# A change to a kernel

A Trainium2 kernel in raw Bass. Each change is traced through the code before it is run; then its result is given, and at the end why.

## The inputs

From the reference program:

~~~python
D_MODEL = 1024
BATCH = 1
SEQ = 2048
DEPTH = 1
DEC_BATCH = 8
DEC_SEQ = 16
PAST_LEN = 512
CHUNK = 64
HEAD_DIM = 64
N_FOX_HEADS = 8
FOX_WIDTH = N_FOX_HEADS * HEAD_DIM
SSM_CH_PER_GROUP = 16
SSM_GROUPS = 16
SSM_WIDTH = SSM_GROUPS * SSM_CH_PER_GROUP
SSM_STATE = 64
N_MEM_HEADS = 4
MEM_WIDTH = N_MEM_HEADS * HEAD_DIM
N_MEM = 256
MIX_WIDTH = FOX_WIDTH + SSM_WIDTH + MEM_WIDTH
Q_BLOCK = 128
EPS = 1e-6
IN_SIZES = (FOX_WIDTH, FOX_WIDTH, FOX_WIDTH, FOX_WIDTH, N_FOX_HEADS, SSM_WIDTH, SSM_WIDTH, MEM_WIDTH, MEM_WIDTH)
IN_COLS = 4 * FOX_WIDTH + N_FOX_HEADS + 2 * SSM_WIDTH + 2 * MEM_WIDTH
kernel_name = "hybrid_fox_s5_memory_stream_step"
~~~

The reference program's inputs, by name, type and shape:

~~~text
x_prompt: float32 [1, 2048, 1024]
x_sample: float32 [8, 16, 1024]
mem_prompt: float32 [1, 256, 1024]
cache_fox_k: float32 [1, 8, 512, 8, 64]
cache_fox_v: float32 [1, 8, 512, 8, 64]
cache_fox_logf: float32 [1, 8, 512, 8]
state_ssm_re: float32 [1, 8, 16, 64]
state_ssm_im: float32 [1, 8, 16, 64]
cache_mem_k: float32 [1, 8, 256, 4, 64]
cache_mem_v: float32 [1, 8, 256, 4, 64]
norm_g: float32 [1, 1024]
w_in: float32 [1, 1024, 3080]
b_forget: float32 [1, 8]
fox_q_norm: float32 [1, 64]
fox_k_norm: float32 [1, 64]
ssm_a_re: float32 [1, 16, 64]
ssm_a_im: float32 [1, 16, 64]
ssm_log_dt: float32 [1, 16]
ssm_b_re: float32 [1, 16, 64, 16]
ssm_b_im: float32 [1, 16, 64, 16]
ssm_c_re: float32 [1, 16, 16, 64]
ssm_c_im: float32 [1, 16, 16, 64]
ssm_d: float32 [1, 16, 16]
w_glu: float32 [1, 256, 256]
b_glu: float32 [1, 256]
mem_norm: float32 [1, 1024]
w_mem_kv: float32 [1, 1024, 512]
mem_q_norm: float32 [1, 64]
mem_k_norm: float32 [1, 64]
w_out: float32 [1, 1024, 1024]
~~~

## The kernel

This version passes the check below. Parts that the changes do not touch are left out, as marked.

~~~python
from contextlib import ExitStack
import numpy as np
import concourse.bass as bass
from concourse import mybir
P = 128
D_MODEL = 1024
KC = D_MODEL // P
SEQ = 2048
DEC_BATCH = 8
DEC_SEQ = 16
TOKENS = SEQ + DEC_BATCH * DEC_SEQ
TILES = TOKENS // P
PROMPT_TILES = SEQ // P
PAST = 512
HD = 64
FOX_HEADS = 8
FOX = FOX_HEADS * HD
GROUPS = 16
CH = 16
SSM = GROUPS * CH
STATE = 64
MEM_HEADS = 4
MEM = MEM_HEADS * HD
N_MEM = 256
EPS = 1e-6
MASKED = -1e30
C_FQ, C_FK, C_FV, C_FG = 0, FOX, 2 * FOX, 3 * FOX
C_FF = 4 * FOX
C_SU = C_FF + FOX_HEADS
C_SG = C_SU + SSM
C_MQ = C_SG + SSM
C_MG = C_MQ + MEM
C_END = C_MG + MEM
# ... lines 34 to 36 left out
ALU = mybir.AluOpType
ACT = mybir.ActivationFunctionType
AX = mybir.AxisListType
class Place:
    def __init__(self, nc, stack, prefix):
        self.nc, self.stack, self.prefix, self.sems = nc, stack, prefix, []
        stack.callback(self.clear)
    def clear(self):
        if self.sems:
            self.nc.clear_and_free_semaphores(self.sems)
            self.nc.all_engine_barrier()
    def sb(self, name, shape, dt=F32):
        return self.stack.enter_context(self.nc.sbuf_tensor(f"{self.prefix}_{name}", shape, dt))
    def ps(self, name, shape, dt=F32):
        return self.stack.enter_context(self.nc.psum_tensor(f"{self.prefix}_{name}", shape, dt))
    def sem(self, name):
        self.sems.append(self.nc.alloc_semaphore(name=f"{self.prefix}_{name}"))
        return self.sems[-1]
def fl(ap):
    return ap.bitcast(F32)
def hold(eng, sem, value, s_held):
    eng.wait_ge(sem, value)
    eng.sem_inc(s_held, 1)
# ... lines 60 to 79 left out
    def __init__(self, kind, n, nat=None, last=None, gain=None, scale=1.0, scratch=None, bias=None):
        self.kind, self.n, self.nat, self.last = kind, n, nat, last
        self.gain, self.scale, self.scratch, self.bias = gain, scale, scratch, bias
        self.heads = n // HD
def project(nc, K, name, sources, w_runs, w_dram, gain_dram, groups, schedule, banks_turned):
# ... lines 85 to 88 left out
    KT = banks_turned
    with ExitStack() as stack:
        a = Place(nc, stack, name)
        wh, wl = a.sb("wh", [P, KC, ncols], F32R), a.sb("wl", [P, KC, ncols], F32R)
        RAW = 3
# ... lines 94 to 154 left out
        def rows(t):
            if isinstance(t, int) and t >= sources[0][1]:
                return sources[1][0]
            return sources[0][0][bass.ts(t, P), :]
        def tiles(eng, body):
            for t in range(2):
                body(t, t)
            if looped:
                with eng.Fori(1, looped // 2) as i:
                    for u in range(2):
                        body(i * 2 + u, u)
            for t in range(max(looped, 2), ntiles):
                body(t, t % 2)
        def last_tile(t):
            return isinstance(t, int) and t == ntiles - 1
        def bank(t, k):
            return k % 2 if KT % 2 == 0 else (t * KT + k) % 2
        def turned_pieces(g):
            return [p for p in groups[g] if p.kind in ("heads", "turned")]
        block = stack.enter_context(nc.Block())
        @block.sync
        def _(sp):
# ... lines 177 to 197 left out
            def body(t, u):
# ... lines 199 to 202 left out
                for step in schedule:
                    if step[0] == "G":
                        for p in groups[step[1]]:
                            if p.nat:
                                sp.wait_ge(p.s_stage, t + 1)
                                sp.dma_start(p.nat(t), p.stage[:, u, :]).then_inc(p.s_out[u], 16)
                            if p.last is not None and last_tile(t):
                                sp.wait_ge(p.s_stage, t + 1)
                                sp.dma_start(p.last, p.stage[:, u, :]).then_inc(p.s_out[u], 16)
# ... lines 212 to 228 left out
        def _(pe):
            def turn_x(t, u):
                pe.wait_ge(s_x[u], (t - u) * 8 + 16)
                pe.wait_ge(s_xtl, t * 2)
                for h in range(2):
                    for c in range(4):
                        at = (4 * h + c) * P
                        last = nc.tensor.transpose(xt_ps[h][:, c, :], x[:, u, at:at + P], K.ident[:, :])
                    last.then_inc(s_xt, 1)
            def products_as_weights_come():
                for c in range(KC):
                    pe.wait_ge(s_wl, c + 1)
                    at = 0
                    for g, pieces in enumerate(groups):
                        n = sum(p.n for p in pieces)
                        for k, (xs, ws) in enumerate(((xth, wh), (xtl, wh), (xth, wl))):
                            last = nc.tensor.matmul(g_ps[g][:, 0:n], xs[:, 0, c, :], ws[:, c, at:at + n],
                                                    start=(c == 0 and k == 0), stop=(c == KC - 1 and k == 2))
                        if c == KC - 1:
                            last.then_inc(s_g[g], 1)
                        at += n
            first_product = next(step for step in schedule if step[0] == "G")
            def body(t, u):
                for step in schedule:
                    if step[0] == "X" and not last_tile(t):
                        turn_x(t + 1, 1 - u)
                    if step[0] == "G":
# ... lines 256 to 258 left out
                        pe.wait_ge(s_xtl, (t + 1) * 2)
                        if isinstance(t, int) and t == 0:
                            if step == first_product:
                                products_as_weights_come()
# ... lines 263 to 265 left out
                        for c in range(KC):
                            for k, (xs, ws) in enumerate(((xth, wh), (xtl, wh), (xth, wl))):
                                last = nc.tensor.matmul(g_ps[g][:, 0:n], xs[:, u, c, :], ws[:, c, at:at + n],
                                                        start=(c == 0 and k == 0), stop=(c == KC - 1 and k == 2))
                        last.then_inc(s_g[g], 1)
                    if step[0] == "T":
# ... lines 272 to 292 left out
        def _(act):
            act.sem_inc(s_tev, 1)
            def split_x(t, u):
                for h in range(2):
                    act.wait_ge(s_xt, t * 2 + h + 1)
                    nc.scalar.activation(xth[:, u, 4 * h:4 * h + 4, :], xt_ps[h][:, :, :], ACT.Copy).then_inc(s_xth, 1)
                act.wait_ge(s_x[u], (t - u) * 8 + 16)
                act.wait_ge(s_ssq, t)
                nc.scalar.activation(squares[:, :], x[:, u, :], ACT.Square, accum_out=ssq[:, u:u + 1]).then_inc(s_ssq, 1)
# ... lines 302 to 306 left out
            def body(t, u):
                for step in schedule:
                    if step[0] == "X" and not last_tile(t):
                        split_x(t + 1, 1 - u)
                    if step[0] == "G":
# ... lines 312 to 360 left out
        def _(dve):
            def split_x(t, u):
                for h in range(2):
                    dve.wait_ge(s_xth, t * 2 + h + 1)
                    nc.vector.tensor_tensor(xtl[:, u, 4 * h:4 * h + 4, :], xt_ps[h][:, :, :],
                                            fl(xth[:, u, 4 * h:4 * h + 4, :]), ALU.subtract).then_inc(s_xtl, 1)
# ... lines 367 to 392 left out
            def body(t, u):
                for step in schedule:
                    if step[0] == "X" and not last_tile(t):
                        split_x(t + 1, 1 - u)
                    if step[0] == "H":
# ... lines 398 to 438 left out
        def _(pool):
            heads = [p for ps in groups for p in ps if p.kind == "heads"]
            per_tile = 2 + 2 * len(heads)
            def row_rms(t, u, base):
                hold(pool, s_ssq, t + 1, s_held_pool)
                nc.gpsimd.tensor_scalar(var[:, 0:1], ssq[:, u:u + 1], 1.0 / D_MODEL, EPS, ALU.mult,
                                        ALU.add).then_inc(s_pool, 1)
                pool.wait_ge(s_pool, base + 1)
                nc.gpsimd.tensor_tensor(rstd[:, u:u + 1], var[:, 0:1], K.neghalf[:, 0:1], ALU.pow).then_inc(s_pool, 1)
                hold(pool, s_pool, base + 2, s_held_pool)
                nc.gpsimd.tensor_scalar(half[:, u:u + 1], rstd[:, u:u + 1], 0.5, None, ALU.mult).then_inc(s_rstd, 1)
            def body(t, u):
                n = 0
                for step in schedule:
                    base = t * per_tile + 2 + n
                    if step[0] == "X" and not last_tile(t):
                        for s in sum(dve_reads, []):
                            pool.wait_ge(s, t)
# ... lines 457 to 476 left out
def decay_phase(nc, K, D):
    NG = TILES * FOX_HEADS
    with ExitStack() as stack:
# ... lines 480 to 493 left out
        C = FOX_HEADS
        NS = DEC_BATCH * C
# ... lines 496 to 516 left out
        def _(pool):
            nc.gpsimd.memset(ones[:, :], 1.0).then_inc(s_ones, 1)
        @block.scalar
        def _(act):
            act.wait_ge(s_abs, 1)
            nc.scalar.activation(e[:, :], ab[:, :], ACT.Exp, scale=-1.0).then_inc(s_e, 1)
            act.wait_ge(s_e, 1)
            nc.scalar.activation(ab[:, :], e[:, :], ACT.Ln, bias=K.one[:, 0:1]).then_inc(s_ln, 1)
            act.wait_ge(s_sum, 1)
            nc.scalar.activation(hi[:, :], csum[:, :], ACT.Copy).then_inc(s_hi, 1)
# ... lines 527 to 549 left out
        def _(pe):
            pe.wait_ge(s_lf, 1)
            for i in range(4):
                for j in range(4):
                    last = nc.tensor.transpose(ps[i][0:C, j, :], lf[:, (4 * i + j) * C:(4 * i + j + 1) * C],
                                               K.ident[:, :])
                last.then_inc(s_t, 1)
            pe.wait_ge(s_cache, 16 * (PAST // P))
            for k in range(PAST // P):
                last = nc.tensor.transpose(ps[4][0:NS, k, :], cache[:, k, :, :].rearrange("p b h -> p (b h)"),
                                           K.ident[:, :])
            last.then_inc(s_t, 1)
def ssm_phase(nc, K, D, I, O):
    L = 16
    PAIRS = GROUPS // 2
    NB = SEQ // L
    NBS = NB + DEC_BATCH
    J = TOKENS // 8
    PAD = 7 * CH
    LEVELS = NB.bit_length() - 1
    NS = PAIRS * DEC_BATCH
# ... lines 571 to 573 left out
    ROUND = 12582912.0
    RE, IM = 0, 1
    with ExitStack() as stack:
# ... lines 577 to 600 left out
        before = a.sb("before", [P, 2, PAIRS, NBS])
# ... lines 602 to 611 left out
        NA, NLOAD = 2 + 2, 1 + 2 + 2 * PAIRS + 1 + 2 * PAIRS + 2
        CHUNK = GROUPS // 4 * J
        block = stack.enter_context(nc.Block())
        def ys(k):
            return u[:, 4 * k:4 * k + 4, :].rearrange("p g j -> p (g j)")
        @block.sync
        def _(sp):
            def load(dst, src, sem=None):
                sp.dma_start(dst, src).then_inc(sem or s_load, 16)
# ... lines 621 to 698 left out
        def _(dve):
            steps = [0]
            def do(ins):
                steps[0] += 1
                ins.then_inc(s_dve, 1)
                dve.wait_ge(s_dve, steps[0])
            V = nc.vector
            def mul(o, x, y):
                do(V.tensor_tensor(o, x, y, ALU.mult))
            def cmul(o_re, o_im, x_re, x_im, y_re, y_im, p, q):
                mul(p, x_re, y_re)
                mul(q, x_im, y_im)
                do(V.tensor_tensor(o_re, p, q, ALU.subtract))
                mul(p, x_re, y_im)
                mul(q, x_im, y_re)
                do(V.tensor_tensor(o_im, p, q, ALU.add))
# ... lines 715 to 743 left out
            def by_pair(x):
                return x.rearrange("p (g q) -> p g q", g=PAIRS)
# ... lines 746 to 850 left out
        def _(pe):
            T = nc.tensor
            pe.wait_ge(s_load, 16 * NLOAD)
            for k in range(2):
                last = T.transpose(ps[7][:, k * P:(k + 1) * P], craw[:, k, :], K.ident[:, :])
            last.then_inc(s_ct, 1)
            for k in range(2):
                last = T.transpose(ps[6][:, k * NS:(k + 1) * NS], hraw[:, k, :], K.ident[0:NS, 0:NS])
            last.then_inc(s_h0, 1)
            pe.wait_ge(s_wb, 1)
            for g in range(PAIRS):
                if g >= 2:
                    pe.wait_ge(s_mats, g - 1)
                for b in range(2):
                    for r in (RE, IM):
                        at = (2 * b + r) * P
                        last = T.transpose(ps[g % 2][:, at:at + P],
                                           wb[:, r, g, 8 * b:8 * b + 8, :].rearrange("p s q -> p (s q)"), K.ident[:, :])
                last.then_inc(s_wbt, 1)
            pe.wait_ge(s_bc, 1)
            for k in range(PAIRS):
                if k >= 2:
                    pe.wait_ge(s_kread, 2 * (k - 1))
                for r in range(2):
                    rows = slice(r * STATE, (r + 1) * STATE)
                    for c in (RE, IM):
                        last = T.matmul(ps[2 + 2 * r + k % 2][0:CH, 0:L * CH], bbar[rows, c, k, :],
                                        ca[rows, c, k, 0:L, :].rearrange("p t q -> p (t q)"),
                                        start=c == RE, stop=c == IM)
                last.then_inc(s_kern, 1)
            pe.wait_ge(s_kread, 2 * PAIRS)
            pe.wait_ge(s_uin, 16 * 8)
            pe.wait_ge(s_mats, PAIRS)
            for g in range(PAIRS):
                if g >= 2:
                    pe.wait_ge(s_dread, g - 1)
                for r in range(2):
                    for c in (RE, IM):
                        for b in range(2):
                            last = T.matmul(ps[2 + g % 2][r * STATE:(r + 1) * STATE, c * NBS:(c + 1) * NBS],
                                            wbt[:, g, b, c, r * STATE:(r + 1) * STATE],
                                            u[:, 2 * g + r, :].rearrange("p (c b) -> p b c", b=2)[:, b, :],
                                            start=b == 0, stop=b == 1)
                last.then_inc(s_drive, 1)
            pe.wait_ge(s_toep, 16 * 8)
            pe.wait_ge(s_before, 1)
            for g in range(GROUPS):
                if g >= 4:
                    pe.wait_ge(s_yread, g - 3)
                rows = slice(g % 2 * STATE, (g % 2 + 1) * STATE)
                halves = u[:, g, :].rearrange("p (c b) -> p b c", b=2)
                for b in range(2):
                    out = ps[g % 4][:, b * NBS:(b + 1) * NBS]
                    for k in range(b + 1):
                        T.matmul(out, toep[:, g, (b - k) * P:(b - k + 1) * P], halves[:, k, :], start=k == 0, stop=False)
                    for c in (RE, IM):
                        last = T.matmul(out, ca[rows, c, g // 2, 1 + 8 * b:9 + 8 * b, :].rearrange("p t q -> p (t q)"),
                                        before[rows, c, g // 2, :], start=False, stop=c == IM)
                last.then_inc(s_y, 1)
            for k in range(2):
                T.transpose(ps[4][0:PAIRS, k * P:(k + 1) * P], end_p[:, k, :], K.ident[:, :])
                last = T.transpose(ps[5][0:NS, k * P:(k + 1) * P], end_s[:, k, :], K.ident[:, :])
            last.then_inc(s_ends, 1)
            pe.wait_ge(s_yt, 16 * 2)
            for n in range(16):
                m, s = n // 8, n % 8
                if n >= 2:
                    pe.wait_ge(s_gtanh, n - 1)
                for c in range(2):
                    last = T.matmul(ps[n % 2][:, 0:J], wglu[:, c, m * P:(m + 1) * P], K.su[:, c, s, :],
                                    start=c == 0, stop=c == 1)
                last.then_inc(s_glu, 1)
class Block512:
    def __init__(self, h, kind, b, out):
        self.h, self.kind, self.b, self.out = h, kind, b, out
        fox = kind == "fox"
        self.key_blocks = 4 * (b + 1) if fox else N_MEM // P
        self.groups = []
        for r in range(4):
            keys = (4 * b + r + 1) * P if fox else N_MEM
            self.groups += [(r, k0, min(512, keys - k0)) for k0 in range(0, keys, 512)]
        self.tops = len(self.groups) // 4
    def first_query(self, k):
        return max(0, k - 4 * self.b) * P if self.kind == "fox" else 0
    def diagonal(self, k):
        return self.kind == "fox" and k >= 4 * self.b
LEAD = 4
LAG = 1
def attention_schedule(blocks):
    steps = [(s, k) for s, b in enumerate(blocks) for k in range(b.key_blocks)]
    start = [steps.index((s, 0)) for s in range(len(blocks))]
    todo = [(s, n) for s, b in enumerate(blocks) for n in range(len(b.groups))]
    width = [blocks[s].groups[n][2] for s, n in todo]
    total = [sum(len(b.groups) for b in blocks[:s + 1]) for s in range(len(blocks))]
    order, done, rows = [], 0, 0
    def maximum():
        nonlocal done
        s, n = todo[done]
        order.append(("max", s, n))
        done += 1
    def turn_rows():
        nonlocal rows
        while rows < len(blocks) and total[rows] <= done:
            order.append(("row", rows))
            rows += 1
    def value(v):
        if steps[v][1] == 0 and steps[v][0] % (len(blocks) // 2) == 0:
            order.append(("split", steps[v][0]))
        order.append(("value",) + steps[v])
        if v + 1 == len(steps) or steps[v + 1][1] == 0:
            order.append(("copy", steps[v][0]))
        if v and steps[v][1] == 0:
            order.append(("turn", steps[v][0] - 1))
    while done < total[0]:
        maximum()
    turn_rows()
    for g in range(2):
        order.append(("keys",) + steps[g])
    order.append(("low",) + steps[0])
    debt = 0
    for g in range(len(steps)):
        debt += max((sum(width[done:total[s]]) - debt) / (max(start[s] - LEAD, g) - g + 1)
                    for s in range(len(blocks))) if done < len(todo) else 0
        ready = rows < len(blocks) and total[rows] <= done
        if ready and g + 2 < len(steps) and steps[g + 2][0] == rows and steps[g + 2][1] == 0:
            turn_rows()
            ready = False
        if g + 2 < len(steps):
            order.append(("keys",) + steps[g + 2])
        if ready:
            turn_rows()
        must = max([total[s] for s in range(len(blocks)) if start[s] - LEAD <= g], default=0)
        while done < len(todo) and (done < must or debt >= width[done]):
            debt = max(0, debt - width[done])
            maximum()
        if g - LAG >= 2 and steps[g - LAG - 1][1] == 0:
            order.append(("norm", steps[g - LAG - 2][0]))
        if g + 1 < len(steps):
            order.append(("low",) + steps[g + 1])
        if g >= LAG:
            value(g - LAG)
    for v in range(len(steps) - LAG, len(steps)):
        value(v)
    last = len(blocks) - 1
    return order + [("turn", last), ("norm", last)]
def prompt_attention(nc, K, D):
    NPAIR = FOX_HEADS // 2
    MQ = SEQ // 2
    PB = 8
    blocks = [Block512(h, kind, b, out) for h in range(2) for kind, b, out in
              (("fox", 0, 0), ("fox", 1, 1), ("mem", 0, 4), ("fox", 2, 2), ("mem", 1, 5), ("fox", 3, 3))]
    order = attention_schedule(blocks)
    BLOCKS, HALF = len(blocks), len(blocks) // 2
    numbers = {e: m for m, e in enumerate(e for e in order if e[0] in ("max", "row"))}
    NMAX = len(numbers)
    STEPS = sum(b.key_blocks for b in blocks)
    step0 = [sum(b.key_blocks for b in blocks[:s]) for s in range(BLOCKS)]
    assert NMAX % 2 == 0 and STEPS % PB == 0
    ROW_C, ROW_MAX = HD, 96
    with ExitStack() as stack:
        a = Place(nc, stack, "attn")
        qa = [a.sb(f"qa{h}", [P, SEQ], F32R) for h in range(2)]
        qb = [a.sb(f"qb{h}", [ROW_MAX + 1, SEQ], F32R) for h in range(2)]
        ka = [a.sb(f"ka{h}", [P, SEQ], F32R) for h in range(2)]
        kb = [a.sb(f"kb{h}", [ROW_MAX + 1, SEQ], F32R) for h in range(2)]
        v = [a.sb(f"v{h}", [P, PROMPT_TILES, HD + 1]) for h in range(2)]
        mqa = [a.sb(f"mqa{h}", [P, MQ], F32R) for h in range(2)]
        mqb = [a.sb(f"mqb{h}", [HD + 1, MQ], F32R) for h in range(2)]
        mka = [a.sb(f"mka{h}", [P, N_MEM], F32R) for h in range(2)]
        mkb = [a.sb(f"mkb{h}", [HD + 1, N_MEM], F32R) for h in range(2)]
        mv = [a.sb(f"mv{h}", [P, N_MEM // P, HD + 1]) for h in range(2)]
        vh, vl = ([a.sb(f"{k}{h}", [P, PROMPT_TILES, HD + 1], F32R) for h in range(2)] for k in ("vh", "vl"))
        mvh, mvl = ([a.sb(f"{k}{h}", [P, N_MEM // P, HD + 1], F32R) for h in range(2)] for k in ("mvh", "mvl"))
# ... lines 1024 to 1026 left out
        rden = a.sb("rden", [P, 2, 4])
        out = a.sb("out", [P, 2, HALF, 4, HD])
        turned = a.sb("turned", [HD + 1, 512])
        m_ps = [a.ps(f"sm{i}", [P, 512]) for i in range(2)]
# ... lines 1031 to 1040 left out
        LOADS, VLOADS, STORES, FILLS = 6, 7, 2, 6
        block = stack.enter_context(nc.Block())
        def own(i, n, each):
            return i * each + (max(n, 0) + 1)
        @block.sync
        def _(sp):
            with sp.Fori(0, NPAIR) as i:
                for h in range(2):
                    head = i * 2 + h
                    def load(dst, src):
                        sp.dma_start(dst, src).then_inc(s_load[h], 16)
                    def vload(dst, src):
                        sp.dma_start(dst, src).then_inc(s_vload[h], 16)
                    def row(x, lo, hi):
                        return x[bass.ds(head, 1), lo:hi, 0:SEQ].rearrange("o p t -> (o p) t")
                    def mem_row(x, lo, hi, at, n):
                        return x[bass.ds(i, 1), lo:hi, at:at + n].rearrange("o p t -> (o p) t")
                    sp.wait_ge(s_norm, i * BLOCKS + (1 + h * HALF))
                    load(fl(qa[h][:, :]), row(D.q, 0, P))
                    load(fl(ka[h][0:HD, :]), row(D.k, 0, HD))
# ... lines 1061 to 1073 left out
        def _(pe):
            for s in (s_keys, s_value, s_max, s_back):
                pe.sem_inc(s, 1)
            with pe.Fori(0, NPAIR) as i:
                for what, s, *n in order:
# ... lines 1079 to 1081 left out
                    if what == "max":
                        r, k0, width = b.groups[n[0]]
                        m = numbers[what, s, n[0]]
                        bank, q = m_ps[m % 2], slice(q0 + r * P, q0 + (r + 1) * P)
                        if n[0] == 0 and s % HALF == 0:
                            pe.wait_ge(s_fill[h], FILLS)
                            pe.wait_ge(s_load[h], (i + 1) * (16 * LOADS))
                        if n[0] == 0 and s % HALF == 2:
                            pe.wait_ge(s_vload[h], (i + 1) * (16 * VLOADS))
                        pe.wait_ge(s_top, own(i, m - 1, NMAX))
# ... lines 1092 to 1094 left out
                                nc.tensor.matmul(bank[:, width - P:width], K.identb[:, :], K.causal[:, :],
                                                 start=False, stop=False)
                            nc.tensor.matmul(bank[:, 0:width], qb[h][0:ROW_C + 2, q], kb[h][0:ROW_C + 2, k0:k0 + width],
                                             start=False, stop=True).then_inc(s_max, 1)
                        else:
                            nc.tensor.matmul(bank[:, 0:width], mqa[h][:, q], mka[h][:, 0:width], start=True, stop=False)
                            nc.tensor.matmul(bank[:, 0:width], mqb[h][0:HD, q], mkb[h][0:HD, 0:width],
                                             start=False, stop=True).then_inc(s_max, 1)
                    if what == "row":
                        m = numbers[what, s]
                        pe.wait_ge(s_negmax, own(i, s + 1, BLOCKS))
                        pe.wait_ge(s_top, own(i, m - 1, NMAX))
                        for r in range(4):
                            last = nc.tensor.transpose(m_ps[m % 2][0:1, r * P:(r + 1) * P], negmax[:, s % 2, r:r + 1],
                                                       K.ident[:, :])
                        last.then_inc(s_max, 1)
                    if what == "keys":
                        k, g = n[0], step0[s] + n[0]
                        at = b.first_query(k)
                        bank, keys, q = k_ps[g % 3], slice(k * P, (k + 1) * P), slice(q0 + at, q0 + 512)
                        if k == 0:
                            pe.wait_ge(s_top, own(i, numbers["row", s] + 1, NMAX))
                        pe.wait_ge(s_exp, own(i, 2 * (g - 2), 2 * STEPS))
                        if fox:
                            nc.tensor.matmul(bank[:, at:512], ka[h][:, keys], qa[h][:, q], start=True, stop=False)
                            if b.diagonal(k):
                                nc.tensor.matmul(bank[:, at:at + P], K.causal[:, :], K.identb[:, :], start=False, stop=False)
                            nc.tensor.matmul(bank[:, at:512], kb[h][:, keys], qb[h][:, q],
                                             start=False, stop=True).then_inc(s_keys, 1)
                        else:
                            nc.tensor.matmul(bank[:, :], mka[h][:, keys], mqa[h][:, q], start=True, stop=False)
                            nc.tensor.matmul(bank[:, :], mkb[h][:, keys], mqb[h][:, q],
                                             start=False, stop=True).then_inc(s_keys, 1)
                    if what == "value":
                        k, g = n[0], step0[s] + n[0]
                        pe.wait_ge(s_low, own(i, g + 1, STEPS))
                        if k == 0 and s % HALF == 0:
                            pe.wait_ge(s_vl, own(i, 2 * (h + 1), 4))
                        if k == 0:
                            pe.wait_ge(s_copy, own(i, s - 1, BLOCKS))
                        at = b.first_query(k)
                        hi, lo = (vh[h], vl[h]) if fox else (mvh[h], mvl[h])
                        for j, (vals, part) in enumerate(((hi, probs_h), (hi, probs_l), (lo, probs_h))):
                            last = nc.tensor.matmul(v_ps[s % 2][:, at:512], vals[:, k, :], part[:, g % PB, at:512],
                                                    start=(k == 0 and j == 0), stop=(k == b.key_blocks - 1 and j == 2))
                        last.then_inc(s_value, 1)
                    if what == "turn":
                        pe.wait_ge(s_copy, own(i, s + 1, BLOCKS))
                        pe.wait_ge(s_norm, own(i, s, BLOCKS) + HALF)
                        for r in range(4):
                            last = nc.tensor.transpose(o_ps[:, r, :], turned[:, r * P:(r + 1) * P], K.ident[0:HD + 1, 0:HD + 1])
                        last.then_inc(s_back, 1)
        @block.scalar
        def _(act):
            act.sem_inc(s_exp, 1)
            act.sem_inc(s_copy, 1)
            act.sem_inc(s_vh, 1)
            for h in range(2):
                act.sem_inc(s_store[h], 16 * STORES)
            with act.Fori(0, NPAIR) as i:
                def store(h):
                    head = i * 2 + h
                    act.wait_ge(s_norm, own(i, (h + 1) * HALF, BLOCKS) + HALF)
                    act.dma_start(D.fox[0:SEQ, bass.ds(head * HD, HD)].rearrange("(t p) d -> p t d", p=P),
                                  out[:, h, 0:4, :, :].rearrange("p b t d -> p (b t) d")).then_inc(s_store[h], 16)
                    act.dma_start(D.mem[h * MQ:(h + 1) * MQ, bass.ds(i * HD, HD)].rearrange("(t p) d -> p t d", p=P),
                                  out[:, h, 4:6, :, :].rearrange("p b t d -> p (b t) d")).then_inc(s_store[h], 16)
                for what, s, *n in order:
                    if what == "copy":
                        act.wait_ge(s_value, own(i, step0[s] + blocks[s].key_blocks, STEPS))
                        act.wait_ge(s_back, own(i, s, BLOCKS))
                        nc.scalar.activation(turned[:, :], v_ps[s % 2][:, :], ACT.Copy).then_inc(s_copy, 1)
                    if what == "split":
                        h = blocks[s].h
                        act.wait_ge(s_vload[h], (i + 1) * (16 * VLOADS))
                        nc.scalar.activation(vh[h][:, :, :], v[h][:, :, :], ACT.Copy).then_inc(s_vh, 1)
                        nc.scalar.activation(mvh[h][:, :, :], mv[h][:, :, :], ACT.Copy).then_inc(s_vh, 1)
                    if what != "keys":
                        continue
                    g, at = step0[s] + n[0], blocks[s].first_query(n[0])
                    act.wait_ge(s_keys, own(i, g + 1, STEPS))
                    act.wait_ge(s_low, own(i, g - PB + 1, STEPS))
                    nc.scalar.activation(probs[:, g % PB, at:512], k_ps[g % 3][:, at:512], ACT.Exp).then_inc(s_exp, 1)
                    act.wait_ge(s_value, own(i, g - PB + 1, STEPS))
                    nc.scalar.activation(probs_h[:, g % PB, at:512], k_ps[g % 3][:, at:512], ACT.Exp).then_inc(s_exp, 1)
                    if s == HALF + 1 and n[0] == 0:
                        store(0)
                store(1)
            for h in range(2):
                act.wait_ge(s_store[h], 16 * STORES * (1 + NPAIR))
        @block.gpsimd
        def _(pool):
            for h in range(2):
                nc.gpsimd.memset(fl(kb[h][ROW_C:ROW_MAX, :]), 0.0).then_inc(s_fill[h], 1)
                nc.gpsimd.memset(fl(kb[h][ROW_MAX:ROW_MAX + 1, :]), 1.0).then_inc(s_fill[h], 1)
                nc.gpsimd.memset(fl(mkb[h][HD:HD + 1, :]), 1.0).then_inc(s_fill[h], 1)
        @block.vector
        def _(dve):
            for h in range(2):
                nc.vector.memset(fl(qb[h][ROW_C:ROW_MAX, :]), 0.0).then_inc(s_zero, 1)
                dve.wait_ge(s_zero, h + 1)
                nc.vector.memset(fl(qb[h][ROW_C:ROW_C + 2, :]), 1.0).then_inc(s_fill[h], 1)
                nc.vector.memset(v[h][:, :, HD:HD + 1], 1.0).then_inc(s_fill[h], 1)
                nc.vector.memset(mv[h][:, :, HD:HD + 1], 1.0).then_inc(s_fill[h], 1)
            for s in (s_top, s_negmax, s_rden, s_vl, s_low):
                dve.sem_inc(s, 1)
            dve.sem_inc(s_norm, 1 + HALF)
            with dve.Fori(0, NPAIR) as i:
                for what, s, *n in order:
                    b = blocks[s]
                    if what == "max":
                        r, k0, width = b.groups[n[0]]
                        m = numbers[what, s, n[0]]
                        top = tops[:, s % 2, n[0]:n[0] + 1]
                        if n[0] == 0:
                            dve.wait_ge(s_negmax, own(i, s - 1, BLOCKS))
                        dve.wait_ge(s_max, own(i, m + 1, NMAX))
                        nc.vector.tensor_reduce(top, m_ps[m % 2][:, 0:width], AX.X, ALU.max).then_inc(s_top, 1)
                        if n[0] == len(b.groups) - 1:
                            dve.wait_ge(s_top, own(i, m + 1, NMAX))
                            if s >= 2:
                                dve.wait_ge(s_max, own(i, numbers["row", s - 2] + 1, NMAX))
                            nc.vector.tensor_reduce(negmax[:, s % 2, :],
                                                    tops[:, s % 2, 0:4 * b.tops].rearrange("p (r n) -> p r n", n=b.tops),
                                                    AX.X, ALU.max, negate=True).then_inc(s_negmax, 1)
                    if what == "split":
                        for j, (x, hi, lo) in enumerate(((v, vh, vl), (mv, mvh, mvl))):
                            dve.wait_ge(s_vh, own(i, 2 * b.h + j + 1, 4))
                            nc.vector.tensor_tensor(lo[b.h][:, :, :], x[b.h][:, :, :], fl(hi[b.h][:, :, :]),
                                                    ALU.subtract).then_inc(s_vl, 1)
                    if what == "low":
                        g, at = step0[s] + n[0], b.first_query(n[0])
                        dve.wait_ge(s_exp, own(i, 2 * g + 2, 2 * STEPS))
                        dve.wait_ge(s_value, own(i, g - PB + 1, STEPS))
                        nc.vector.tensor_tensor(probs_l[:, g % PB, at:512], probs[:, g % PB, at:512],
                                                fl(probs_h[:, g % PB, at:512]), ALU.subtract).then_inc(s_low, 1)
                    if what == "row":
                        m = numbers[what, s]
                        dve.wait_ge(s_max, own(i, m + 1, NMAX))
                        q = slice(b.b * 512, (b.b + 1) * 512)
                        row = qb[b.h][ROW_MAX:ROW_MAX + 1, q] if b.kind == "fox" else mqb[b.h][HD:HD + 1, q]
                        nc.vector.tensor_copy(row, m_ps[m % 2][0:1, :]).then_inc(s_top, 1)
                    if what == "norm":
                        dve.wait_ge(s_back, own(i, s + 1, BLOCKS))
                        dve.wait_ge(s_norm, own(i, s - 1, BLOCKS) + HALF)
                        nc.vector.reciprocal(rden[:, s % 2, :], o_ps[:, :, HD]).then_inc(s_rden, 1)
                        dve.wait_ge(s_rden, own(i, s + 1, BLOCKS))
                        if s % HALF == 0:
                            dve.wait_ge(s_store[b.h], (i + 1) * (16 * STORES))
                        nc.vector.tensor_tensor(out[:, b.h, b.out, :, :], o_ps[:, :, 0:HD],
                                                rden[:, s % 2, :, None].to_broadcast([P, 4, HD]), ALU.mult).then_inc(s_norm, 1)
def sample_attention(nc, K, D, w_out):
    B, T = DEC_BATCH, DEC_SEQ
    KT = PAST // P
    HP, MP = FOX_HEADS // 2, MEM_HEADS // 2
    MROWS = MEM_HEADS * T
    KEYS = PAST + T
    with ExitStack() as stack:
        a = Place(nc, stack, "smp")
        qn, kn, mqn = a.sb("qn", [P, FOX]), a.sb("kn", [P, FOX]), a.sb("mqn", [P, MEM])
        qt, knt, mqt = a.sb("qt", [P, HP, P]), a.sb("knt", [P, HP, P]), a.sb("mqt", [P, MP, P])
        qblk = [a.sb(f"qblk{u}", [P, 32 + HP * (P + 32)]) for u in range(2)]
        mqblk = [a.sb(f"mqblk{u}", [P, 32 + MP * (MROWS + 32)]) for u in range(2)]
        kc, vc = a.sb("kc", [P, 2, KT, FOX]), a.sb("vc", [P, 2, KT, FOX])
        mk, mv = a.sb("mk", [P, 2, N_MEM // P, MEM]), a.sb("mv", [P, 2, N_MEM // P, MEM])
        vn, dec = a.sb("vn", [P, 2, FOX]), a.sb("dec", [P, 2, KEYS])
        kt, mkt = a.sb("kt", [P, 2, HP, PAST]), a.sb("mkt", [P, 2, MP, N_MEM])
        sel, rep = a.sb("sel", [P, FOX_HEADS, T]), a.sb("rep", [P, FOX_HEADS, T], BF16)
        top, negmax, den, rden = (a.sb(k, [P, 2]) for k in ("top", "negmax", "den", "rden"))
        mneg, mden, mrden = (a.sb(k, [MROWS, 2]) for k in ("mneg", "mden", "mrden"))
        probs, mprobs = a.sb("probs", [P, KEYS]), a.sb("mprobs", [MROWS, N_MEM])
# ... lines 1266 to 1278 left out
        KLOADS, LOADS = 2, 4
        block = stack.enter_context(nc.Block())
        def streams(eng, body):
            for b in range(2):
                body(b, b, 0)
            with eng.Fori(1, B // 2 - 1) as i:
                for u in range(2):
                    body(i * 2 + u, u, i)
            for b in range(B - 2, B):
                body(b, b % 2, b // 2)
        def fills(b, u, i):
            return [(f, (5 * u + f) % 2, i * 5 + (5 * u + f) // 2) for f in range(5)]
# ... lines 1291 to 1300 left out
            def one_of(b):
                return slice(b, b + 1) if isinstance(b, int) else bass.ds(b, 1)
            def load_keys(b, u):
                sp.dma_start(kc[:, u, :, :], D.cache_k[one_of(b), :, :].rearrange("o (k p) c -> p (o k) c", p=P))\
                    .then_inc(s_kload[u], 16)
                sp.dma_start(mk[:, u, :, :], D.cache_mk[one_of(b), :, :].rearrange("o (k p) c -> p (o k) c", p=P))\
                    .then_inc(s_kload[u], 16)
            def load(b, u):
                def one(dst, src):
                    sp.dma_start(dst, src).then_inc(s_load[u], 16)
                bb = one_of(b)
                one(dec[0:FOX_HEADS, u, :], D.decay_s[bb, :, :].rearrange("o h c -> (o h) c"))
                one(vc[:, u, :, :], D.cache_v[bb, :, :].rearrange("o (k p) c -> p (o k) c", p=P))
                one(mv[:, u, :, :], D.cache_mv[bb, :, :].rearrange("o (k p) c -> p (o k) c", p=P))
                one(vn[0:T, u, :], D.o_v_s.rearrange("(b t) c -> b t c", t=T)[bb, :, :].rearrange("o t c -> (o t) c"))
# ... lines 1316 to 1320 left out
            def body(b, u, i):
                bb = one_of(b)
                if not isinstance(b, int) or b + 2 < B:
                    sp.wait_ge(s_turn, b * 5 + 5)
                    load_keys(b + 2, u)
                sp.wait_ge(s_out, b + 2)
                sp.dma_start(wide[bb, :, :].rearrange("o r c -> (o r) c"), out[:, u, :]).then_inc(s_store[u], 16)
                sp.wait_ge(s_mout, b + 2)
                sp.dma_start(mwide[bb, :, :].rearrange("o r c -> (o r) c"), mout[:, u, :]).then_inc(s_store[u], 16)
                if not isinstance(b, int) or b + 2 < B:
                    load(b + 2, u)
# ... lines 1332 to 1342 left out
        def _(pool):
            nc.gpsimd.memset(sel[:, :, :], 0.0).then_inc(s_sel, 1)
            nc.gpsimd.memset(rep[:, :, :], 0.0).then_inc(s_sel, 1)
            pool.wait_ge(s_sel, 2)
            nc.gpsimd.affine_select(out=sel[:, :, :], in_=sel[:, :, :], compare_op=ALU.not_equal, fill=1.0, base=0,
                                    pattern=[[-1, FOX_HEADS], [0, T]], channel_multiplier=1).then_inc(s_sel, 1)
            nc.gpsimd.affine_select(out=rep[:, :, :], in_=rep[:, :, :], compare_op=ALU.not_equal, fill=1.0, base=0,
                                    pattern=[[0, FOX_HEADS], [-1, T]], channel_multiplier=1).then_inc(s_sel, 1)
        @block.tensor
        def _(pe):
            X = nc.tensor
# ... lines 1354 to 1361 left out
            def turn_keys(b, u, i):
                pe.wait_ge(s_kload[u], (i + 1) * (16 * KLOADS))
                for f, bank, before in fills(b, u, i):
                    pe.wait_ge(s_read[bank], before + 1)
                    for j in range(4):
                        src = (kc[:, u, j, f * P:(f + 1) * P] if f < HP else mk[:, u, j % 2, (j // 2) * P:(j // 2 + 1) * P])
                        last = X.transpose(t_ps[bank][:, j * P:(j + 1) * P], src, K.ident[:, :])
                    last.then_inc(s_turn, 1)
# ... lines 1370 to 1423 left out
            def keys(b, u, i):
                for f, bank, before in fills(b, u, i):
                    if bank == 1:
                        act.wait_ge(s_turn, b * 5 + (f + 1))
                        dst = kt[:, u, f, :] if f < HP else mkt[:, u, :, :].rearrange("p h k -> p (h k)")
                        nc.scalar.activation(dst, t_ps[1][:, :], ACT.Copy).then_inc(s_read[1], 1)
# ... lines 1430 to 1452 left out
        def _(dve):
            V = nc.vector
# ... lines 1455 to 1465 left out
            def keys(b, u, i):
                for f, bank, before in fills(b, u, i):
                    if bank == 0:
                        dve.wait_ge(s_turn, b * 5 + (f + 1))
                        dst = kt[:, u, f, :] if f < HP else mkt[:, u, :, :].rearrange("p h k -> p (h k)")
                        V.tensor_copy(dst, t_ps[0][:, :]).then_inc(s_read[0], 1)
            def blocks(b, u):
                for r in range(2):
                    rows = slice(r * HD, (r + 1) * HD)
                    V.tensor_copy(qblk[u][rows, r * T:r * T + HP * (P + 32)].rearrange("p (h w) -> p h w", h=HP)[:, :, 0:T],
                                  qt[rows, :, bass.ts(b, T)])
                    last = V.tensor_copy(mqblk[u][rows, r * T:r * T + MP * (MROWS + 32)]
                                         .rearrange("p (h w) -> p h w", h=MP)[:, :, 0:T], mqt[rows, :, bass.ts(b, T)])
                last.then_inc(s_blk, 1)
# ... lines 1480 to 1507 left out
def output_phase(nc, K, D):
    KF, KS = FOX // P, SSM // P
    with ExitStack() as stack:
# ... lines 1511 to 1522 left out
        LOADS = 5
        block = stack.enter_context(nc.Block())
        PARTS = ((0, 4), (6, 8), (4, 6))
        def tiles(eng, body):
            for t in range(2):
                body(t, t)
            with eng.Fori(1, PROMPT_TILES // 2 - 1) as i:
                for u in range(2):
                    body(i * 2 + u, u)
            for t in range(PROMPT_TILES - 2, TILES):
                body(t, t % 2)
        def rows(array, sample, t):
            if isinstance(t, int) and t == PROMPT_TILES:
                return sample
            return array[bass.ts(t, P), :]
        @block.sync
        def _(sp):
            def load(t, u):
                def one(dst, src):
                    sp.dma_start(dst, src).then_inc(s_in[u], 16)
                one(fox[:, u, 0, :], D.fox[bass.ts(t, P), :])
                one(fox[:, u, 1, :], D.fox_gate[bass.ts(t, P), :])
                one(mem[:, u, 0, :], D.mem[bass.ts(t, P), :])
                one(mem[:, u, 1, :], D.mem_gate[bass.ts(t, P), :])
                one(ssm[:, u, :, :], D.ssm[:, bass.ts(t, P)].rearrange("(c p) t -> p c t", p=P))
            def load_x(t, u):
                sp.dma_start(x[:, u, :], rows(D.x, D.xs, t)).then_inc(s_xin[u], 16)
# ... lines 1550 to 1554 left out
            def body(t, u):
                more = not isinstance(t, int) or t + 2 < TILES
                if more:
                    sp.wait_ge(s_ml, t * 3 + 3)
                    load(t + 2, u)
                for h in range(2):
                    sp.wait_ge(s_y[h], t + 1)
                sp.dma_start(rows(D.y, D.ys, t), y[:, u, :]).then_inc(s_store[u], 16)
                if more:
                    load_x(t + 2, u)
# ... lines 1565 to 1568 left out
        def _(pool):
            def body(t, u):
                pool.wait_ge(s_in[u], (t - u) * (8 * LOADS) + 16 * LOADS)
                pool.wait_ge(s_xt, t * 2 + 2)
                nc.gpsimd.tensor_tensor(mix[:, u, 0:FOX], fox[:, u, 0, :], fox[:, u, 1, :], ALU.mult).then_inc(s_mix, 1)
                nc.gpsimd.tensor_tensor(mix[:, u, FOX:], mem[:, u, 0, :], mem[:, u, 1, :], ALU.mult).then_inc(s_mix, 1)
            tiles(pool, body)
        @block.tensor
        def _(pe):
            pe.sem_inc(s_xt, 4)
            def turn(t, u):
                pe.wait_ge(s_mix, t * 2 + 2)
                pe.wait_ge(s_ml, t * 3)
                for h, n in ((0, KF), (1, MEM // P)):
                    for c in range(n):
                        at = h * FOX + c * P
                        last = nc.tensor.transpose(xt_ps[h][:, c, :], mix[:, u, at:at + P], K.ident[:, :])
                    last.then_inc(s_xt, 1)
            def body(t, u):
                for h in range(2):
                    if h == 1 and not (isinstance(t, int) and t == TILES - 1):
                        turn(t + 1, 1 - u)
                    pe.wait_ge(s_ml, t * 3 + 3)
                    pe.wait_ge(s_y[h], t)
                    for c in range(KC):
                        for k, (ms, ws) in enumerate(((mh, K.w_hi), (ml, K.w_hi), (mh, K.w_lo))):
                            last = nc.tensor.matmul(y_ps[h][:, :], ms[:, u, c, :], ws[:, c, h * 512:(h + 1) * 512],
                                                    start=(c == 0 and k == 0), stop=(c == KC - 1 and k == 2))
                    last.then_inc(s_g[h], 1)
            turn(0, 0)
            tiles(pe, body)
        @block.scalar
        def _(act):
            def split(t, u):
                for k, (lo, hi) in enumerate(PARTS):
                    if k < 2:
                        act.wait_ge(s_xt, t * 2 + k + 5)
                        src = xt_ps[k][:, 0:hi - lo, :]
                    else:
                        act.wait_ge(s_in[u], (t - u) * (8 * LOADS) + 16 * LOADS)
                        src = ssm[:, u, :, :]
                    nc.scalar.activation(mh[:, u, lo:hi, :], src, ACT.Copy).then_inc(s_mh, 1)
            def body(t, u):
                if not (isinstance(t, int) and t == TILES - 1):
                    split(t + 1, 1 - u)
            split(0, 0)
            tiles(act, body)
        @block.vector
        def _(dve):
            def split(t, u):
                for k, (lo, hi) in enumerate(PARTS):
                    dve.wait_ge(s_mh, t * 3 + (k + 1))
                    src = xt_ps[k][:, 0:hi - lo, :] if k < 2 else ssm[:, u, :, :]
                    nc.vector.tensor_tensor(ml[:, u, lo:hi, :], src, fl(mh[:, u, lo:hi, :]), ALU.subtract).then_inc(s_ml, 1)
            def body(t, u):
                for h in range(2):
                    if h == 1 and not (isinstance(t, int) and t == TILES - 1):
                        split(t + 1, 1 - u)
                    dve.wait_ge(s_g[h], t + 1)
                    if h == 0:
                        dve.wait_ge(s_store[u], (t - u) * 8 + 16)
                        dve.wait_ge(s_xin[u], (t - u) * 8 + 16)
                    cols = slice(h * 512, (h + 1) * 512)
                    nc.vector.tensor_tensor(y[:, u, cols], y_ps[h][:, :], x[:, u, cols], ALU.add).then_inc(s_y[h], 1)
# ... lines 1633 to 1636 left out
def build(nc, I, O):
    K, D = Names(), Names()
    with ExitStack() as stack:
        a = Place(nc, stack, "all")
        def scratch(name, shape):
            return nc.dram_tensor("scratch_" + name, shape, F32).ap()
# ... lines 1643 to 1669 left out
        def tile_rows(prompt, sample=None):
            def rows(t):
                if sample is not None and isinstance(t, int) and t == PROMPT_TILES:
                    return sample
                return prompt[bass.ts(t, P), :]
            return rows
# ... lines 1676 to 1709 left out
_INS = ["x_prompt", "x_sample", "mem_prompt", "cache_fox_k", "cache_fox_v", "cache_fox_logf",
# ... lines 1711 to 1714 left out
_OUTS = [("y_prompt", (1, SEQ, D_MODEL)), ("y_sample", (DEC_BATCH, DEC_SEQ, D_MODEL)),
# ... lines 1716 to 1723 left out
def kernel(**inputs):
    import concourse.bacc as bacc
    from concourse.bass_utils import run_bass_kernel_spmd
    nc = bacc.Bacc("TRN2", target_bir_lowering=False, num_devices=1)
    arrays = {f"in_{n}": np.ascontiguousarray(inputs[n]) for n in _INS}
    ins = {n: nc.dram_tensor(f"in_{n}", arrays[f"in_{n}"].shape, F32, kind="ExternalInput").ap() for n in _INS}
    outs = {n: nc.dram_tensor(f"out_{n}", shape, F32, kind="ExternalOutput").ap() for n, shape in _OUTS}
    build(nc, ins, outs)
    r = run_bass_kernel_spmd(nc, [arrays], core_ids=[0])
    return tuple(r.results[0][f"out_{n}"] for n, _ in _OUTS)
~~~

## The check

Each version is built for the chip and then run in the instruction-level simulator with its race detector on. The run must end, and the outputs must be finite and agree with the reference within bounds. A version can fail by a data race, a semaphore race, a deadlock, NaN or inf, wrong values, a read of memory that it has not written, or a refusal by the build. The simulator fills memory that was never written with NaN and refuses most reads of bytes that still belong to an earlier tile. The race detector takes semaphore waits and drains, with what follows from them, as order. Queue order serves between TensorE's matmuls and transposes, except in the row-tile case below; on another engine it does not order a compute instruction's write after an earlier compute instruction's read, whatever the distance. It also counts as data races, when nothing orders them, two engines on one PSUM bank and 32-partition quadrant, reads included; two matmuls from different row tiles of one tiling mode into one bank and quadrant; and two Pool instructions in which different Q7 cores both read or both write the same 16 partitions, the cores being counted from each operand's start partition. A wait on an engine's compute instruction covers its earlier compute instructions. Most reads of SBUF or PSUM bytes last written under another tensor's name are refused, padding included.

## Change 1, to the kernel above

~~~diff
--- before.py
+++ after.py
@@ -935,7 +935,7 @@
     def diagonal(self, k):
         return self.kind == "fox" and k >= 4 * self.b
 LEAD = 4
-LAG = 1
+LAG = 2
 def attention_schedule(blocks):
     steps = [(s, k) for s, b in enumerate(blocks) for k in range(b.key_blocks)]
     start = [steps.index((s, 0)) for s in range(len(blocks))]
@@ -1177,7 +1177,7 @@
                     nc.scalar.activation(probs[:, g % PB, at:512], k_ps[g % 3][:, at:512], ACT.Exp).then_inc(s_exp, 1)
                     act.wait_ge(s_value, own(i, g - PB + 1, STEPS))
                     nc.scalar.activation(probs_h[:, g % PB, at:512], k_ps[g % 3][:, at:512], ACT.Exp).then_inc(s_exp, 1)
-                    if s == HALF + 1 and n[0] == 0:
+                    if s == HALF + 1 and n[0] == 4:
                         store(0)
                 store(1)
             for h in range(2):
~~~

### Trace

1. Hunks.
   - `LAG = 1` becomes `LAG = 2`. In `attention_schedule`, each `value` and its attached `split`, `copy`, `turn` and `norm` come one step later relative to `keys`, `low`, `max` and `row`. Buffers: `v`, `mv`, `vh`, `vl`, `mvh`, `mvl`, `probs*`, `v_ps`, `turned`, `o_ps`, `rden`, `out`.
   - `store(0)` moves from `n[0] == 0` to `n[0] == 4` of block `HALF + 1`. Touches `out[:, 0]`, `s_norm` and `s_store[0]` on the Activation queue.

2. Schedule numbers. Key blocks per half are 4, 8, 2, 12, 2, 16 = 44, so STEPS = 88. Starts are 0, 4, 12, 14, 26, 28, 44, 48, 56, 58, 70, 72. The loop emits `value(g - 2)` for g = 2..87, so v = 0..85, and the tail `range(86, 88)` adds 86 and 87. All 88 appear once. `max` and `row` placement does not use `LAG`, so NMAX and its assert are unchanged.

3. Is each `norm` still emitted, and after its `turn`? With v = g - LAG the test is v >= 2 and `steps[v - 1][1] == 0`, naming block `steps[v - 2][0]`. Block 0: turn at value 4 (g = 6), norm at g = 7. Block 2 (mem, values 12 and 13): turn 2 at value 14, norm 2 before value 15. Block 10: turn at value 72, norm before value 73. Block 11 is appended last. The tail v = 86, 87 would need a start at 85 or 86, and there is none. Twelve turns and twelve norms.

4. Does the eight-slot `probs` ring still suffice? `keys` G is emitted at g = G-2 and waits `s_value` own(G-7), that is value G-8, emitted at g = G-6. `s_low` G-8 was emitted at G-9. `low` G sits at G-1 and also waits for value G-8. Every awaited item is earlier in the order. G = 8: value 0 at g = 2, keys 8 at g = 6. For i = 1, G < 8 waits for 1·88+1, all earlier values. The slots are covered by waits, so the longer lag consumes slack only.

5. PSUM. `k_ps[g % 3]`: PE waits `own(i, 2 * (g - 2), ...)`, both exponentials of g-3, independent of LAG. `v_ps[s % 2]`: first value waits for `s_copy` own(s-1), the copy of s-2; the copy waits for all values of s. `o_ps`: turn s waits for `s_norm` own(s)+HALF, norm s-1, which precedes it in the order. `turned`: copy s waits for `s_back` own(s), turn s-1, emitted with the first value of s. Even two-value mem blocks keep that sequence. Bank sharing between engines stays closed by these waits.

6. Accumulation: could interleaving break a group? Each block's values occupy one `v_ps` bank, start only at k = 0, j = 0; keys, maxima and transposes use other banks. The zero region in the Trainium skill's PSUM page is one bank's quadrants, so no group clears another.

7. Splits. `split` precedes value 0 or 44. ACT waits `s_vload`, DVE waits `s_vh`, PE waits `s_vl`. Overwriting `vh` in the next pair follows ACT's copies, which waited on that half's values. The sync-side value loads lie in the left-out part; split and norm order is unchanged.

8. `store(0)`. It needs `s_norm` >= 12i+6+1+6: norms 0..5. Turn 5 comes with value 44 at g = 46, norm 5 at g = 47. `keys` 52, holding the store now, is emitted at g = 50. Could ACT block something norm 5 needs? Norm 5 needs turn 5, copy 5 (value 43, g = 45) and DVE work through g = 47, whose exponentials reach keys 49 at most. ACT has issued all of that before 52. Block 7 has eight key blocks, so n = 4 occurs once per pair.

9. Does the later store collide with rewriting `out`? Norm 0 of pair i waits `s_store[0]` >= 32(i+1): 32 initially, 64 for i = 1, after both DMAs of pair 0. The next increments come only after norm 5 of that pair, beyond the wait. Norms 6..11 write `out[:, 1]`. The final wait is 32·5 = 160, matching 32+4·32.

10. Next-pair loads. `s_norm` >= 12i+1 for h = 0 gives 13 at i = 1: 7 initial plus six norms, so half 0's keys and values have completed. h = 1 asks 19, all twelve. The counts follow norms, not the lag.

11. Weighing: waits go to earlier entries of one common order, and buffers keep their waits. The riskiest point is `store(0)` reading `out[:, 0]`, closed by `act.wait_ge(s_norm, own(i, (h + 1) * HALF, BLOCKS) + HALF)`. No fault is found; a pass is forecast.

Verdict before the run: it passes the check (chance of passing: 95 in 100).

### Result

The version passed the check.

## Why change 1 passed

A near version deadlocked:

~~~text
DeadlockException: Deadlock detected!
simulate(): machine quiescent with 6 timeline(s) still parked — deadlock:
  Core 0: DVE waits for ACT, ACT waits for DVE.
  The program has branches, so an instruction said to be still to come may never run.
  Core 0: DVE is stuck at I-9067 (TensorTensor, kernel.py:1223): attn_values_hi (Sem113) is 3 and must be >= 4. ACT I-7598 (Activation, kernel.py:1170) adds 1 on each pass of its loop, and ACT is stuck in that loop at I-11693; 3 more instructions would add to it.
[cut]
~~~

From that version to this one:

~~~diff
--- before.py
+++ after.py
@@ -1178,5 +1178,5 @@
                     act.wait_ge(s_value, own(i, g - PB + 1, STEPS))
                     nc.scalar.activation(probs_h[:, g % PB, at:512], k_ps[g % 3][:, at:512], ACT.Exp).then_inc(s_exp, 1)
-                    if s == HALF + 1 and n[0] == 0:
+                    if s == HALF + 1 and n[0] == 4:
                         store(0)
                 store(1)
~~~

The order is safest to test at `store(0)`, a wait on the Activation queue. It needs norm 5: `s_norm` at 13 in pair 0. Norm 5 follows turn 5, which PE issues after value 44. Value 44 waits for `s_vl`, so for DVE's split subtraction, which waits for ACT's split of block 6.

With `LAG = 2`, that split and value 44 are emitted at g = 46, after `keys` 48. The near version called `store(0)` at `keys` 48, ahead of its own split. ACT then waits for a norm that needs ACT's later split. The message fits: `attn_values_hi` is 3 and must be 4; in pair 0 `own(i, 2 * b.h + j + 1, 4)` with h = 1, j = 0 is 4, and one initial increment plus two from the first split make 3. ACT's I-11693 is likely the store's wait; its line is cut.

`if s == HALF + 1 and n[0] == 4:` moves the store to `keys` 52, at g = 50, after the split at g = 46 and norm 5 at g = 47. With `LAG = 1` the split came at g = 45, before `keys` 48, which protected the old place. The rule comes from the code: an in-order queue must not wait on work that needs its own later instruction. The message shows that cycle.

On a chip. No chip run of this version is shown, and a pass in the simulator leaves that open.

The trace in hindsight. Step 8 decided it: it placed the store at g = 50 and asked whether ACT could block what norm 5 needs. It answered in general terms, naming exponentials up to `keys` 49 but not the split of block 6, the link on which the near version hung; step 7 listed the split's waits without joining them to the store. Steps 5 and 6 lean partly on left-out allocations of `k_ps`, `v_ps` and `o_ps`, and step 7 leaves the sync-side value loads open. The pass settles these for the simulator's check of this version.

To carry over. When a schedule lag grows, recompute where each store's blocking wait falls against every later instruction of the same queue that the awaited work needs, operand splits included.
